# Two-layer encoder with latent attention, mLSTM, retention and feed-forward blocks

A Trainium2 kernel in Tile, and a series of changes to it. Each change is traced through the code, then its result is given.

The kernel runs `DEPTH = 2` encoder layers over 256 tokens of width 2048. `Stream` loads weight chunks in the order of `weight_plan`, and TensorE multiplies float32r high and low parts into PSUM tiles of tags `m` and `s`. The main code of `layer` issues the projections with `nat` and `stat`, and their evacuations place results in SBUF tiles that share tags such as `hlo`, `hhi` and `nat`. Attention heads, gates, convolutions and retention are generators that `pump` advances by at most two steps per call, each after the tasks listed in its `after`. `finish` runs a task to the end, and its prerequisites as far as its `after` asks, where the main code needs the result.

## The inputs

The reference program's inputs, by name, type and shape:

~~~text
x: float32 [1, 256, 2048]
positions: int32 [1, 256]
g_mix: float32 [2, 2048]
w_in: float32 [2, 2048, 4432]
b_gates: float32 [2, 16]
w_conv: float32 [2, 3, 1024]
g_ml_out: float32 [2, 512]
g_ret_out: float32 [2, 512]
g_q_norm: float32 [2, 512]
w_q_up: float32 [2, 512, 1536]
g_kv_norm: float32 [2, 256]
w_kv_up: float32 [2, 256, 2048]
w_out: float32 [2, 2048, 2048]
g_ffn: float32 [2, 2048]
w_ff1: float32 [2, 2048, 8192]
w_ff2: float32 [2, 8192, 2048]
g_final: float32 [2048]
~~~

## The kernel

This version passes the check below. Parts that the changes do not touch are left out, as marked.

~~~python
import math
from contextlib import ExitStack
import numpy as np
import concourse.bass as bass
import concourse.tile as tile
from concourse import mybir
from concourse._compat import with_exitstack
F32 = mybir.dt.float32
F32R = mybir.dt.float32r
I32 = mybir.dt.int32
AF = mybir.ActivationFunctionType
ALU = mybir.AluOpType
AX = mybir.AxisListType
PSUM = bass.MemoryType.PSUM
P = 128
S = 256
D = 2048
DEPTH = 2
KT = D // P
IN_W = 4432
FF = 4 * D
NGRP = 8
CH = 1024
EPS = 1e-6
NEG = -1e30
ML_SCALE = 128 ** -0.5
MLA_SCALE = 192 ** -0.5
NRAW = 4
NHL = 4
C_MASK = 0
C_DEC = 256
C_SC = 768
C_FREQ = 784
C_W = 816
G_MIX, G_FFN, G_ML, G_RET, G_Q, G_KV, W_CONV, B_GATE, PAR_W = 0, 16, 32, 36, 40, 44, 46, 70, 86
def weight_plan():
    plan = []
    def nat(key, l, mat, kts, c0, w):
        per = max(1, CH // w)
        if not plan:
            kts0, kts = kts[:2], kts[2:]
            chunks = [([k], c0, w) for k in kts0]
        else:
            chunks = []
        chunks += [(kts[i:i + per], c0, w) for i in range(0, len(kts), per)]
        plan.append((key, l, mat, chunks))
    def stat(key, l, mat, kts, tiles):
        per = CH // P
        pairs = [(t, k) for t in tiles for k in kts]
        chunks = [pairs[i:i + per] for i in range(0, len(pairs), per)]
        plan.append((key, l, mat, chunks))
    k16 = list(range(16))
    kout = [8, 9, 10, 11, 12, 13, 14, 15, 0, 1, 2, 3, 4, 5, 6, 7]
    for l in range(DEPTH):
        nat("c_q", l, "w_in", k16, 1024, 512)
        nat("c_kv", l, "w_in", k16, 1536, 336)
        nat("r_qk", l, "w_in", k16, 1872, 512)
        for h in range(0, 8, 4):
            stat(("kn", h), l, "w_kv_up", [0, 1], [h, h + 1, h + 2, h + 3])
        for b in range(2):
            nat(("v", b), l, "w_kv_up", [0, 1], 1024 + 512 * b, 512)
        for h in range(0, 8, 2):
            stat(("qn", h), l, "w_q_up", [0, 1, 2, 3], [h, h + 1])
        nat("qr", l, "w_q_up", [0, 1, 2, 3], 1024, 512)
        stat("ml_q", l, "w_in", k16, [0, 1, 2, 3])
        stat("ml_k", l, "w_in", k16, [4, 5, 6, 7])
        nat("ml_v", l, "w_in", k16, 2384, 512)
        nat("r_v", l, "w_in", k16, 2896, 512)
        nat("ml_o", l, "w_in", k16, 3408, 512)
        nat("r_g", l, "w_in", k16, 3920, 512)
        for part, kk in (("a", kout[:8]), ("b", kout[8:])):
            for b in range(2):
                nat(("out" + part, b), l, "w_out", kk, 512 * b, 512)
        for b in range(2, 4):
            nat(("out", b), l, "w_out", kout, 512 * b, 512)
        def ff1(g, i):
            f = g * 8 + 2 * i
            if g == 0 and i == 0:
                for half in range(2):
                    for t in range(2):
                        stat(("ff1", f + t, half), l, "w_ff1", k16[8 * half:8 * half + 8], [f + t])
            else:
                stat(("ff1", f), l, "w_ff1", k16, [f, f + 1])
        def ff2(g, b):
            nat(("ff2", g, b), l, "w_ff2", [g * 8 + i for i in range(8)], 512 * b, 512)
        for i in range(4):
            ff1(0, i)
# ... lines 88 to 93 left out
def chunk_width(chunk):
    if isinstance(chunk, tuple):
        return len(chunk[0]) * chunk[2]
    return len(chunk) * P
def in_columns():
    r = np.arange
    return np.concatenate([
        r(0, 1024), r(3600, 4112), r(4112, 4432), r(2048, 2064), r(2064, 2576),
        r(1024, 1536), r(2576, 3088), r(1536, 2048), r(3088, 3600)])
def q_up_columns():
    c = np.arange(1536).reshape(8, 192)
    return np.concatenate([c[:, :128].reshape(-1), c[:, 128:].reshape(-1)])
def kv_up_columns():
    c = np.arange(2048).reshape(8, 256)
    return np.concatenate([c[:, :128].reshape(-1), c[:, 128:].reshape(-1)])
def lay_out_weights(inputs):
    mats = {}
    for l in range(DEPTH):
        mats["w_in", l] = np.asarray(inputs["w_in"])[l][:, in_columns()]
        mats["w_q_up", l] = np.asarray(inputs["w_q_up"])[l][:, q_up_columns()]
        mats["w_kv_up", l] = np.asarray(inputs["w_kv_up"])[l][:, kv_up_columns()]
# ... lines 115 to 131 left out
                    dst[:, i * P:(i + 1) * P] = m[k][:, t * P:(t + 1) * P]
            off += P * w
    return flat
def constants():
    c = np.zeros((P, C_W), np.float64)
    s = np.arange(P)[:, None]
    l = np.arange(P)[None, :]
    fwd = np.where(s <= l, 0.0, NEG)
    bwd = np.where(s >= l, 0.0, NEG)
    c[:, C_MASK:C_MASK + 256] = np.concatenate([fwd, bwd], axis=1)
    gam = np.float32(1.0) - np.exp2(np.float32(-5.0) - np.arange(4, dtype=np.float32))
    lg = np.log(gam.astype(np.float64)).astype(np.float32).astype(np.float64)
    lr = lg[::-1]
    i = np.arange(P, dtype=np.float64)
    for h in range(4):
        dec = (np.where(s <= l, np.exp(np.where(s <= l, l - s, 0) * lg[h]), 0.0)
               + np.where(s >= l, np.exp(np.where(s >= l, s - l, 0) * lr[h]), 0.0))
        c[:, C_DEC + h * P:C_DEC + (h + 1) * P] = dec * 0.125
        c[:, C_SC + h] = np.exp((128 - i) * lr[h])
# ... lines 151 to 159 left out
        def cols(name):
            return np.asarray(inputs[name])[l].reshape(-1, P).T
# ... lines 162 to 172 left out
class Stream:
    def __init__(self, nc, pool, w, plan):
        self.nc, self.pool, self.w = nc, pool, w
        self.sizes = [chunk_width(c) for _, _, _, cs in plan for c in cs]
        self.offs = np.concatenate([[0], np.cumsum([P * s for s in self.sizes])]).tolist()
        self.raw, self.parts = {}, {}
        self.nload = self.nprep = 0
    def load(self, upto):
        while self.nload < min(upto, len(self.sizes)):
            i = self.nload
            f = self.sizes[i]
            t = self.pool.tile([P, CH], F32, name=f"wraw{i}", tag="wraw", bufs=NRAW)
            self.nc.sync.dma_start(
                out=t[:, :f], in_=self.w[self.offs[i]:self.offs[i + 1]].rearrange("(p f) -> p f", p=P))
            self.raw[i] = t
            self.nload += 1
    def prep(self, upto):
        while self.nprep < min(upto, len(self.sizes)):
# ... lines 191 to 194 left out
            hi = self.pool.tile([P, CH], F32R, name=f"whi{i}", tag="whi", bufs=NHL)
            lo = self.pool.tile([P, CH], F32R, name=f"wlo{i}", tag="wlo", bufs=NHL)
# ... lines 197 to 201 left out
    def get(self, i):
        self.prep(i + NHL - 1)
        self.parts.pop(i - 1, None)
        return self.parts[i]
@with_exitstack
def encoder_kernel(ctx: ExitStack, tc: tile.TileContext, xin, posin, w, par, const, gfin, out, dump=None):
    nc = tc.nc
    plan = weight_plan()
    one = ctx.enter_context(tc.tile_pool(name="one", bufs=1))
    wp = ctx.enter_context(tc.tile_pool(name="wp", bufs=4))
    ap = ctx.enter_context(tc.tile_pool(name="ap", bufs=1))
    sp = ctx.enter_context(tc.tile_pool(name="sp", bufs=2))
    pm = ctx.enter_context(tc.tile_pool(name="pm", bufs=4, space=PSUM))
    pside = ctx.enter_context(tc.tile_pool(name="pside", bufs=4, space=PSUM))
    dp = ctx.enter_context(tc.tile_pool(name="dp", bufs=2, space=bass.MemoryType.DRAM))
    ctx.enter_context(tc.manual_schedule())
    V, A, T = nc.vector, nc.scalar, nc.tensor
    ws = Stream(nc, wp, w, plan)
    cst = one.tile([P, C_W], F32, name="cst")
    head = one.tile([P, P + DEPTH * PAR_W], F32, name="head")
    pos = one.tile([P, 2], I32, name="pos")
    xx = one.tile([P, 2, D], F32, name="xx")
    x = [xx[:, t, :] for t in range(2)]
    xT = one.tile([P, KT, 2, S], F32R, name="xT")
    cosf = one.tile([P, 2, 64], F32, name="cosf")
    sinf = one.tile([P, 2, 64], F32, name="sinf")
    ss = one.tile([P, 2, 4], F32, name="ss")
    rs = one.tile([P, 2], F32, name="rs")
    rs2 = one.tile([P, 2], F32, name="rs2")
# ... lines 231 to 241 left out
    warm = sp.tile([P, 512], mybir.dt.bfloat16, name="warm", tag="junk", bufs=1)
    V.memset(warm, 0.0)
    wps = pm.tile([P, 512], F32, name="wps", tag="m")
    for _ in range(8):
        T.matmul(wps, lhsT=warm[:, :P], rhs=warm, start=True, stop=True)
    def bank(name):
        return pside.tile([P, 512], F32, name=name, tag="s")
    def sumsq(src, acc, width):
        junk = sp.tile([P, 512], mybir.dt.bfloat16, name="junk", tag="junk", bufs=1)
        A.activation(junk[:, :width], src, AF.Square, accum_out=acc)
    def rsqrt(dst, src, n, scale):
        nt = sp.tile([P, 3, n], F32, name="nt", tag=f"nt{n}", bufs=2 if n == 2 else 1)
# ... lines 254 to 263 left out
    def split(*items):
        for hi, lo, src, *g in items:
            A.activation(hi, src, AF.Copy, **({"scale": g[0]} if g else {}))
        for hi, lo, src, *g in items:
            if g:
                V.scalar_tensor_tensor(lo, src, g[0], hi.bitcast(F32), op0=ALU.mult, op1=ALU.subtract)
            else:
                V.tensor_tensor(lo, src, hi.bitcast(F32), op=ALU.subtract)
    def tr(dst, src, n=P):
        T.transpose(dst, src, ident[:n, :n])
    def mm(ps, lhsT, rhs, start=True, stop=True):
        T.matmul(ps, lhsT=lhsT, rhs=rhs, start=start, stop=stop)
    side = []
    now = [0.0]
    class Task:
        def __init__(self, gen, after, delay):
            self.gen, self.after, self.delay = gen, after, delay
            self.n, self.done, self.ready = 0, False, None
        def free(self):
            for d in self.after:
                d, n = d if isinstance(d, tuple) else (d, 1 << 30)
                if not d.done and d.n < n:
                    return False
            if self.ready is None:
                self.ready = now[0] + self.delay
            return True
        def step(self):
            try:
                w = next(self.gen)
                self.n += 1
                self.ready = now[0] + (1.0 if w is None else w)
            except StopIteration:
                self.done = True
                side.remove(self)
        def finish(self, n=1 << 30):
            for d in self.after:
                d, m = d if isinstance(d, tuple) else (d, 1 << 30)
                d.finish(m)
            while not self.done and self.n < n:
                self.step()
    def add(gen, after=(), delay=0.0):
        t = Task(gen, list(after), delay)
        side.append(t)
        return t
    def pump(us, most=2):
        now[0] += us
        for t in list(side):
            if most and t.free() and t.ready <= now[0]:
                t.step()
                most -= 1
    def finish(t):
        t.finish()
    chunk_no = [0]
    def nat_steps(chunks, ps, lh, ll, base, first, last):
# ... lines 318 to 333 left out
    def nat(chunks, lh, ll, evac):
        ps = [pm.tile([P, 512], F32, name="pm", tag="m") for _ in range(2)]
        nat_steps(chunks, ps, lh, ll, 0, True, True)
        evac(ps)
    def stat(chunks, kts, rh, rl, dst):
        for c in chunks:
            hi, lo = ws.get(chunk_no[0])
            for i, (t, k) in enumerate(c):
                whi, wlo = hi[:, i * P:(i + 1) * P], lo[:, i * P:(i + 1) * P]
                o = dst(t)
                ha, la = rh(k), rl(k)
                mm(o, whi, ha, k == kts[0], False)
                mm(o, whi, la, False, False)
                mm(o, wlo, ha, False, k == kts[-1])
                if i % 4 == 3:
                    pump(12 * 256 / 2400)
            chunk_no[0] += 1
    xt_task = {}
    def xboth(k):
        if k // 4 in xt_task:
            xt_task[k // 4].finish(1 + k % 4 // 2)
        return xT[:, k, :, :]
    def xh(k):
        return xboth(k)[:, 0, :]
    def xl(k):
        return xboth(k)[:, 1, :]
    def make_xT(b, g0, l, wait):
        for pr in range(2):
            ps = bank("xt")
            for j in range(2):
                k = 4 * b + 2 * pr + j
                for t in range(2):
                    tr(ps[:, j * S + t * P:j * S + (t + 1) * P], x[t][:, k * P:(k + 1) * P])
            k = 4 * b + 2 * pr
            split(*[(xT[:, k + j, 0, :], xT[:, k + j, 1, :], ps[:, j * S:(j + 1) * S],
                     prm[:, l, g0 + k + j:g0 + k + j + 1]) for j in range(2)])
            yield 0.8 if pr == 0 else wait
        for t in range(2):
            sumsq(x[t][:, b * 512:(b + 1) * 512], ss[:, t, b:b + 1], 512)
    def token_scale(square):
        tot = sp.tile([P, 2], F32, name="tot", tag="tot")
        V.tensor_reduce(tot, ss, axis=AX.X, op=ALU.add)
        yield from rsqrt(rs, tot, 2, 1.0 / D)
        if square:
            V.tensor_tensor(rs2, rs, rs, op=ALU.mult)
            return
        rows = dp.tile([2, P], F32, name="rs_rows")
        rsb = sp.tile([P, 2, P], F32, name="rsb", tag="rsb", bufs=1)
        scale_rows.append(rsb)
        yield 2.4
        nc.scalar.dma_start(out=rows.rearrange("t p -> p t"), in_=rs)
        yield 8.0
        nc.scalar.dma_start(out=rsb, in_=rows.unsqueeze(0).broadcast_to([P, 2, P]))
    def new_xT(b, g0, l, square, wait=0.8):
        xt_task[b] = add(make_xT(b, g0, l, wait), [(xt_task[b - 1], 2)] if b else [])
        if b == 3:
            xt_last[:] = [add(token_scale(square), xt_task.values(), 1.2)]
    xt_last = []
    scale_rows = []
    def rope_tables():
        TWO_PI = 2 * math.pi
        pf = sp.tile([P, 2], F32, name="pf", tag="pf", bufs=1)
        ang = sp.tile([P, 2, 32], F32, name="ang", tag="pT", bufs=1)
        kk = ap.tile([P, 2, 32], F32, name="kk", tag="kr")
        kh = sp.tile([P, 2, 32], F32, name="kh", tag="rp1", bufs=1)
        V.tensor_copy(pf, pos)
        freq = cst[:, C_FREQ:C_FREQ + 32]
        for t in range(2):
            V.tensor_scalar(ang[:, t, :], freq, pf[:, t:t + 1], None, op0=ALU.mult)
        magic = 1.5 * 2 ** 23
        yield 2.4
        V.tensor_scalar(kk, ang, 1.0 / TWO_PI, magic, op0=ALU.mult, op1=ALU.add)
        V.tensor_scalar(kk, kk, magic, None, op0=ALU.subtract)
        V.tensor_scalar(kh, kk, 1.0 / 2048, magic, op0=ALU.mult, op1=ALU.add)
        V.tensor_scalar(kh, kh, magic, 2048.0, op0=ALU.subtract, op1=ALU.mult)
        V.tensor_tensor(kk, kk, kh, op=ALU.subtract)
        yield
        rem = TWO_PI
        parts = []
        for _ in range(4):
            m, e = math.frexp(rem)
            q = math.ldexp(math.floor(m * 2 ** 11) / 2 ** 11, e)
            parts.append(q)
            rem -= q
        for q in parts:
            yield 2.4
            V.scalar_tensor_tensor(ang, kh, -q, ang, op0=ALU.mult, op1=ALU.add)
            V.scalar_tensor_tensor(ang, kk, -q, ang, op0=ALU.mult, op1=ALU.add)
        V.tensor_scalar(ang, ang, 3.1415925, -3.1415925, op0=ALU.min, op1=ALU.max)
        yield
        A.activation(sinf[:, :, 0:32], ang, AF.Sin)
        A.activation(kk, ang, AF.Sin, scale=0.5)
        V.tensor_scalar(sinf[:, :, 32:64], sinf[:, :, 0:32], -1.0, None, op0=ALU.mult)
        V.tensor_tensor(kk, kk, kk, op=ALU.mult)
        for i in range(2):
            V.tensor_scalar(cosf[:, :, i * 32:(i + 1) * 32], kk, -2.0, 1.0, op0=ALU.mult, op1=ALU.add)
        yield
    def rope(dst, src, t, n):
        t1 = sp.tile([P, 512], F32, name="rp1", tag="rp1", bufs=1)[:, :n * 64]
        t2 = ap.tile([P, 512], F32, name="rp2", tag="sgx")[:, :n * 64]
# ... lines 434 to 443 left out
    def hflat(tl):
        return tl.rearrange("p a b -> p (a b)")
    def layer(l):
        g = prm[:, l, :]
        L = {}
        def ev_cq(ps):
            L["cq"] = ap.tile([P, 2, 512], F32, name="cq", tag="nat", bufs=2)
            L["sq"] = sp.tile([P, 2, 2], F32, name="sq", tag="sq", bufs=1)
            for t in range(2):
                A.activation(L["cq"][:, t, :], ps[t], AF.Copy, scale=rs[:, t:t + 1])
                sumsq(L["cq"][:, t, :], L["sq"][:, 0, t:t + 1], 512)
        def cq_task():
            cq = L["cq"]
            L["chi"] = ap.tile([P, 6, S], F32R, name="chi", tag="hhi", bufs=2)
            L["clo"] = ap.tile([P, 6, S], F32R, name="clo", tag="hlo", bufs=2)
            r = sp.tile([P, 2], F32, name="rcq", tag="rcq", bufs=1)
            yield from rsqrt(r, L["sq"][:, 0, :], 2, 1.0 / 512)
            for t in range(2):
                V.tensor_scalar(cq[:, t, :], cq[:, t, :], r[:, t:t + 1], None, op0=ALU.mult)
            yield 5.0
            for pr in range(2):
                ps = bank("cqt")
                for j in range(2):
                    k = 2 * pr + j
                    for t in range(2):
                        tr(ps[:, j * S + t * P:j * S + (t + 1) * P], cq[:, t, k * P:(k + 1) * P])
                split(*[(L["chi"][:, k, :], L["clo"][:, k, :], ps[:, (k % 2) * S:(k % 2 + 1) * S],
                         g[:, G_Q + k:G_Q + k + 1]) for k in (2 * pr, 2 * pr + 1)])
                yield 1.5
        def ev_ckv(ps):
            L["ckv"] = ap.tile([P, 2, 512], F32, name="ckv", tag="nat", bufs=2)
            L["gt"] = sp.tile([P, 2, 16], F32, name="gt", tag="gt", bufs=1)
            for t in range(2):
                A.activation(L["ckv"][:, t, :320], ps[t][:, :320], AF.Copy, scale=rs[:, t:t + 1])
                V.scalar_tensor_tensor(L["gt"][:, t, :], ps[t][:, 320:336], rs[:, t:t + 1],
                                       g[:, B_GATE:B_GATE + 16], op0=ALU.mult, op1=ALU.add)
                sumsq(L["ckv"][:, t, :256], L["sq"][:, 1, t:t + 1], 256)
        def ckv_task():
            ckv = L["ckv"]
            r = sp.tile([P, 2], F32, name="rckv", tag="rckv", bufs=1)
            yield from rsqrt(r, L["sq"][:, 1, :], 2, 1.0 / 256)
            for t in range(2):
                V.tensor_scalar(ckv[:, t, :256], ckv[:, t, :256], r[:, t:t + 1], None, op0=ALU.mult)
            yield 4.0
            ps = bank("ckvt")
            for k in range(2):
                for t in range(2):
                    tr(ps[:, k * S + t * P:k * S + (t + 1) * P], ckv[:, t, k * P:(k + 1) * P])
            split(*[(L["chi"][:, 4 + k, :], L["clo"][:, 4 + k, :], ps[:, k * S:(k + 1) * S],
                     g[:, G_KV + k:G_KV + k + 1]) for k in range(2)])
            yield 1.0
            kr = ap.tile([P, 2, P], F32, name="kr", tag="kr")
            krh = L["krh"] = ap.tile([P, S], F32R, name="krh", tag="krh")
            krl = L["krl"] = ap.tile([P, S], F32R, name="krl", tag="krl")
            for t in range(2):
                rope(kr[:, t, :64], ckv[:, t, 256:320], t, 1)
                V.tensor_copy(kr[:, t, 64:], kr[:, t, :64])
            yield 3.0
            ps = bank("krt")
            for t in range(2):
                tr(ps[:, t * P:(t + 1) * P], kr[:, t, :])
            A.activation(krh, ps[:, :S], AF.Copy)
            V.tensor_tensor(krl[0:64, :], ps[0:64, :S], krh[0:64, :].bitcast(F32), op=ALU.subtract)
        def qr_task():
            qr = L["qr"]
            qd = ap.tile([P, 2, 8, 2, 64], F32, name="qd", tag="hlo", bufs=2)
# ... lines 510 to 514 left out
            qrT = L["qrT"] = ap.tile([P, 8, S], F32R, name="qrT", tag="hhi", bufs=2)
# ... lines 516 to 525 left out
        def mla_head(h):
            qT, kT, qrT, krh, krl, v = L["qT"], L["kT"], L["qrT"], L["krh"], L["krl"], L["v"]
            if h == 0:
                L["y1"] = (ap.tile([P, 8, S], F32R, name="yhi1", tag="hhi", bufs=2),
                           ap.tile([P, 8, S], F32R, name="ylo1", tag="hlo", bufs=2))
            yhi, ylo = L["y1"]
            ps = bank("sc")
            for t in range(2):
                tk = slice(t * P, (t + 1) * P)
                o = ps[:, t * S:(t + 1) * S]
                mm(o, qT[:, h, tk], kT[:, h, :], True, False)
                mm(o, qrT[:, h, tk], krh, False, False)
                mm(o, qrT[0:64, h, tk], krl[0:64, :], False, True)
            mx = sp.tile([P, 4], F32, name="mx", tag="mx")
            sm = sp.tile([P, 4], F32, name="sm", tag="sm")
            V.tensor_reduce(mx[:, 0:2], ps.rearrange("p (t k) -> p t k", t=2), axis=AX.X, op=ALU.max)
            V.tensor_scalar(mx[:, 2:4], mx[:, 0:2], -MLA_SCALE, None, op0=ALU.mult)
            yield 1.2
            pr = sp.tile([P, 2, S], F32, name="pr", tag="pr")
            for t in range(2):
                A.activation(pr[:, t, :], ps[:, t * S:(t + 1) * S], AF.Exp, scale=MLA_SCALE,
                             bias=mx[:, 2 + t:3 + t], accum_out=sm[:, t:t + 1])
            yield 1.2
            V.reciprocal(sm[:, 2:4], sm[:, 0:2])
            for t in range(2):
                V.tensor_scalar(pr[:, t, :], pr[:, t, :], sm[:, 2 + t:3 + t], None, op0=ALU.mult)
            yield 2.4
            ps = bank("pt")
            for k in range(2):
                for t in range(2):
                    tr(ps[:, k * S + t * P:k * S + (t + 1) * P], pr[:, t, k * P:(k + 1) * P])
            pT = sp.tile([P, 2, S], F32, name="pT", tag="pT", bufs=1)
            A.activation(hflat(pT), ps, AF.Copy)
            yield 1.2
            ps = bank("o")
            for k in range(2):
                mm(ps[:, :S], v[:, k, h * P:(h + 1) * P], pT[:, k, :], k == 0, k == 1)
            split((yhi[:, h, :], ylo[:, h, :], ps[:, :S]))
        def gate_task():
# ... lines 565 to 571 left out
            R = lambda n, w, tag: ap.tile([4, w], F32, name=n, tag=tag)
# ... lines 573 to 591 left out
            def seg(tl, d, ch):
                a = tl[:, d * S + ch * P:d * S + (ch + 1) * P]
                return a if d == 0 else a[:, ::-1]
# ... lines 595 to 606 left out
            sc = sp.tile([4, 4], F32, name="gsc", tag="gsc", bufs=1)
# ... lines 608 to 610 left out
            V.scalar_tensor_tensor(mnew, b[:, 127:385:257], NEG, mloc, op0=ALU.add, op1=ALU.max)
            V.tensor_scalar(wend[:, 0:128], c[:, 0:128], b[:, 127:128], None, op0=ALU.add)
            V.tensor_scalar(wend[:, 128:256], c[:, 384:512], b[:, 384:385], None, op0=ALU.add)
            yield 1.2
            V.tensor_scalar(m[:, 0:128], m[:, 0:128], NEG, None, op0=ALU.max)
            V.tensor_scalar(m[:, 128:256], m[:, 128:256], mnew[:, 0:1], None, op0=ALU.max)
            V.tensor_scalar(m[:, 256:384], m[:, 256:384], mnew[:, 1:2], None, op0=ALU.max)
            V.tensor_scalar(m[:, 384:512], m[:, 384:512], NEG, None, op0=ALU.max)
            V.tensor_tensor(ene, b, m, op=ALU.add)
            V.tensor_scalar(m, m, -1.0, None, op0=ALU.mult)
            L["Mx"] = dp.tile([4, 512], F32, name="mx_rows")
            yield 6.0
            nc.scalar.dma_start(out=L["Mx"], in_=m)
            A.activation(ene, ene, AF.Exp, scale=-1.0)
            yield 3.7
            ps = bank("gcol")
            for i in range(4):
                tr(ps[:, 4 * i:4 * i + 4], c[:, i * P:(i + 1) * P], 4)
                tr(ps[:, 16 + 4 * i:20 + 4 * i], ene[:, i * P:(i + 1) * P], 4)
            for d in range(2):
                tr(ps[:, 32 + 4 * d:36 + 4 * d], wend[:, d * P:(d + 1) * P], 4)
            L["col"] = sp.tile([P, 40], F32, name="col", tag="col", bufs=1)
            V.tensor_copy(L["col"], ps[:, :40])
        def ev_qk(i, pr, ps):
            if "mt" not in L:
                L["mt"] = ap.tile([P, 2, 4, S], F32, name="mt", tag="hlo", bufs=2)
            V.tensor_tensor(L["mt"][:, i, 2 * pr:2 * pr + 2, :], ps.rearrange("p (a b) -> p a b", a=2),
                            hflat(scale_rows[-1]).unsqueeze(1).broadcast_to([P, 2, S]), op=ALU.mult)
        def conv_task(i):
            xt = L["mt"][:, i]
            o = ap.tile([P, 4, S], F32, name="mqk", tag=f"mqk{i}")
            L["mT", i] = o
            for h in range(4):
                wc = g[:, W_CONV + (4 * i + h) * 3:W_CONV + (4 * i + h) * 3 + 3]
                oh, xh_ = o[:, h, :], xt[:, h, :]
                V.tensor_scalar(oh, xh_, wc[:, 1:2], None, op0=ALU.mult)
                V.scalar_tensor_tensor(oh[:, 1:S], xh_[:, 0:S - 1], wc[:, 0:1], oh[:, 1:S],
                                       op0=ALU.mult, op1=ALU.add)
                V.scalar_tensor_tensor(oh[:, 0:S - 1], xh_[:, 1:S], wc[:, 2:3], oh[:, 0:S - 1],
                                       op0=ALU.mult, op1=ALU.add)
                yield 1.2
            for j in range(2):
                sg = ap.tile([P, 512], F32, name="sg", tag="sgx")
                o2 = hflat(o[:, 2 * j:2 * j + 2, :])
                A.activation(sg, o2, AF.Sigmoid)
                yield 1.2
                V.scalar_tensor_tensor(o2, o2, ML_SCALE if i == 0 else 1.0, sg, op0=ALU.mult, op1=ALU.mult)
        def ev_mlv(ps):
            finish(gat)
            v = ap.tile([P, 2, 4, 129], F32, name="mlv", tag="mlv")
            L["mlv"] = v
            V.memset(v[:, :, :, 128:129].rearrange("p a b c -> p (a b c)"), 1.0)
            for t in range(2):
                A.activation(v[:, t, :, 0:128], ps[t].rearrange("p (h c) -> p h c", h=4), AF.Copy,
                             scale=rs[:, t:t + 1])
        def ml_head(h):
            qT, kT, v, col, mx = L["mT", 0], L["mT", 1], L["mlv"], L["col"], L["Mx"]
            if "hy" not in L:
                L["hy"] = ap.tile([P, 2, 2, 4, P], F32, name="hy", tag="big1")
                L["hs"] = sp.tile([P, 2, 4], F32, name="hs", tag="hs", bufs=1)
            hb, hs = L["hy"][:, 0], L["hs"]
            wt = sp.tile([P, 768], F32, name="wt", tag="pr")
            nc.scalar.dma_start(out=wt[:, :512], in_=mx[h:h + 1, :].broadcast_to([P, 512]))
            yield 4.0
            for i, j, d in ((4, 2, 1), (5, 1, 0), (0, 0, 0), (3, 3, 1)):
                V.tensor_tensor(wt[:, i * P:(i + 1) * P], wt[:, j * P:(j + 1) * P],
                                cst[:, C_MASK + d * P:C_MASK + (d + 1) * P], op=ALU.add)
            yield 2.4
            for i, cc in enumerate((0, 32, 36, 12, 8, 4)):
                A.activation(wt[:, i * P:(i + 1) * P], wt[:, i * P:(i + 1) * P], AF.Exp, bias=col[:, cc + h:cc + h + 1])
            yield 1.2
            ps = bank("st")
            for t in range(2):
                mm(ps[:, t * S:(t + 1) * S], kT[:, h, t * P:(t + 1) * P], qT[:, h, :], True, True)
            yield 1.2
            V.tensor_tensor(wt[:, :512], wt[:, :512], ps, op=ALU.mult)
            for i, o in ((4, 0), (5, 384)):
                V.tensor_tensor(wt[:, i * P:(i + 1) * P], wt[:, i * P:(i + 1) * P], ps[:, o:o + P], op=ALU.mult)
            yield 2.4
            pn = []
            for d, terms in enumerate((((0, 0, 0), (1, 0, 1), (1, 1, 5)), ((0, 0, 4), (0, 1, 2), (1, 1, 3)))):
                pn.append(bank("num"))
                for j, (l_, s_, i) in enumerate(terms):
                    mm(pn[d][:, l_ * 129:(l_ + 1) * 129], wt[:, i * P:(i + 1) * P], v[:, s_, h, :],
                       j == 0 or terms[j - 1][0] != l_, j == 2 or terms[j + 1][0] != l_)
                yield 1.2
            dn = sp.tile([P, 8], F32, name="dn", tag="dn")
            den, r = dn[:, 0:4], dn[:, 4:8]
            for d in range(2):
                V.tensor_copy(den[:, 2 * d:2 * d + 2], pn[d][:, 128:258:129])
            V.scalar_tensor_tensor(r, den, -1.0, den, op0=ALU.mult, op1=ALU.max)
            V.tensor_tensor(r, r, col[:, 16 + h:32:4], op=ALU.max)
            V.reciprocal(r, r)
            for t in range(2):
                V.tensor_scalar(hb[:, t, h, :], pn[0][:, t * 129:t * 129 + P], r[:, t:t + 1], None, op0=ALU.mult)
                V.scalar_tensor_tensor(hb[:, t, h, :], pn[1][:, t * 129:t * 129 + P], r[:, 2 + t:3 + t],
                                       hb[:, t, h, :], op0=ALU.mult, op1=ALU.add)
            yield 2.4
            for t in range(2):
                sumsq(hb[:, t, h, :], hs[:, t, h:h + 1], P)
        def ev_gate(name, silu):
            def ev(ps):
                o = ap.tile([P, 2, 512], F32, name=name, tag="nat", bufs=2)
                L[name] = o
                for t in range(2):
                    A.activation(o[:, t, :], ps[t], AF.Sigmoid, scale=rs[:, t:t + 1])
                    if silu:
                        V.scalar_tensor_tensor(o[:, t, :], ps[t], rs[:, t:t + 1], o[:, t, :],
                                               op0=ALU.mult, op1=ALU.mult)
            return ev
        def y0():
            if "y0" not in L:
                L["y0"] = (ap.tile([P, 8, S], F32R, name="yhi0", tag="hhi", bufs=2),
                           ap.tile([P, 8, S], F32R, name="ylo0", tag="hlo", bufs=2))
            return L["y0"]
        def head_out(src, stat_, gate, k0, g0):
            yhi, ylo = y0()
            r = sp.tile([P, 2, 4], F32, name="hr", tag="hr", bufs=1)
            yield from rsqrt(r.rearrange("p a b -> p (a b)"), stat_.rearrange("p a b -> p (a b)"), 8, 1.0 / P)
            yield 1.0
            for t in range(2):
# ... lines 732 to 734 left out
                yield 1.2 + t
            for pr in range(2):
                ps = bank("ht")
                for j in range(2):
                    h = 2 * pr + j
                    for t in range(2):
                        tr(ps[:, j * S + t * P:j * S + (t + 1) * P], src[:, t, h, :])
                split(*[(yhi[:, k0 + h, :], ylo[:, k0 + h, :], ps[:, (h % 2) * S:(h % 2 + 1) * S],
                         g[:, g0 + h:g0 + h + 1]) for h in (2 * pr, 2 * pr + 1)])
                yield 1.2
        def ev_rqk(ps):
            L["rqk"] = ap.tile([P, 2, 512], F32, name="rqk", tag="rqk")
            for t in range(2):
                A.activation(L["rqk"][:, t, :], ps[t], AF.Copy, scale=rs[:, t:t + 1])
        def rqk_task():
            for t in range(2):
                rope(L["rqk"][:, t, :], L["rqk"][:, t, :], t, 8)
                yield 2.5
        def ev_rv(ps):
            L["rv"] = ap.tile([P, 2, 512], F32, name="rv", tag="rv")
            for t in range(2):
                A.activation(L["rv"][:, t, :], ps[t], AF.Copy, scale=rs[:, t:t + 1])
        def ret_task():
            rqk, v = L["rqk"], L["rv"]
            sc = ap.tile([P, 2, 512], F32, name="rsc", tag="big3")
            for t in range(2):
                V.tensor_tensor(sc[:, t, :].rearrange("p (h c) -> p h c", c=64),
                                rqk[:, t, :].rearrange("p (h c) -> p h c", c=64),
                                cst[:, C_SC + 8 * t:C_SC + 8 * t + 8].unsqueeze(2).broadcast_to([P, 8, 64]),
                                op=ALU.mult)
                yield 1.2 + t
            rT = ap.tile([P, 6, S], F32, name="rT", tag="big2")
            for pr in range(3):
                ps = bank("rt")
                src = sc if pr == 2 else rqk
                for j in range(2):
                    cc = (pr % 2) * 256 + j * P
                    for t in range(2):
                        tr(ps[:, j * S + t * P:j * S + (t + 1) * P], src[:, t, cc:cc + P])
                A.activation(hflat(rT[:, 2 * pr:2 * pr + 2, :]), ps, AF.Copy)
                yield 1.2
            R = ap.tile([P, 2, 2, P], F32, name="rR", tag="sgx")
            for pair in range(2):
                ps = bank("rst")
                for d in range(2):
                    for j in range(2):
                        h = 2 * pair + j
                        mm(ps[:, (2 * d + j) * P:(2 * d + j + 1) * P],
                           sc[:, d, 256 + pair * P:256 + (pair + 1) * P], v[:, d, h * P:(h + 1) * P], True, True)
                for j in range(2):
                    hp = slice(j * 64, j * 64 + 64)
                    A.activation(R[hp, pair, :, :], ps[hp, :].rearrange("p (d j c) -> p d j c", d=2, j=2)[:, :, j, :],
                                 AF.Copy)
                yield 1.2
            L["rT"], L["rR"] = rT, R
            L["ys"] = sp.tile([P, 2, 4], F32, name="ys", tag="ys", bufs=1)
        def ret_head(h):
# ... lines 792 to 798 left out
            sd = sp.tile([P, 2, P], F32, name="sd", tag="pT", bufs=1)
            dec = cst[:, C_DEC + h * P:C_DEC + (h + 1) * P].unsqueeze(1).broadcast_to([P, 2, P])
            V.tensor_tensor(sd, ps[:, :S].rearrange("p (t c) -> p t c", t=2), dec, op=ALU.mult)
            yield 2.0
# ... lines 803 to 808 left out
            for t in range(2):
                sumsq(yb[:, t, h, :], ys[:, t, h:h + 1], P)
        it = iter([p for p in plan if p[1] == l])
        take = lambda: next(it)[3]
        chi = lambda o: (lambda k: L["chi"][:, o + k, :])
        clo = lambda o: (lambda k: L["clo"][:, o + k, :])
        nat(take(), xh, xl, ev_cq)
        cqt = add(cq_task(), delay=3.0)
        nat(take(), xh, xl, ev_ckv)
        ckt = add(ckv_task(), [(cqt, 1)] + tables, 2.0)
        gat = add(gate_task(), [(ckt, 4)], 1.0)
        nat(take(), xh, xl, ev_rqk)
        finish(ckt)
        L["qT"] = ap.tile([P, 8, S], F32, name="qT", tag="big1")
        L["kT"] = ap.tile([P, 8, S], F32, name="kT", tag="big2")
        L["v"] = ap.tile([P, 2, 1024], F32, name="v", tag="big3")
        for h in range(0, 8, 4):
            ps = [pm.tile([P, 512], F32, name="pm", tag="m") for _ in range(2)]
            stat(take(), [0, 1], chi(4), clo(4),
                 lambda t: ps[(t - h) // 2][:, (t - h) % 2 * S:((t - h) % 2 + 1) * S])
            for j in range(2):
                A.activation(hflat(L["kT"][:, h + 2 * j:h + 2 * j + 2, :]), ps[j], AF.Copy)
        for b in range(2):
            def ev_v(ps):
                for t in range(2):
                    A.activation(L["v"][:, t, b * 512:(b + 1) * 512], ps[t], AF.Copy)
            nat(take(), chi(4), clo(4), ev_v)
        for h in range(0, 8, 2):
            ps = pm.tile([P, 512], F32, name="pm", tag="m")
            stat(take(), [0, 1, 2, 3], chi(0), clo(0), lambda t: ps[:, (t - h) * S:(t - h + 1) * S])
            A.activation(hflat(L["qT"][:, h:h + 2, :]), ps, AF.Copy)
        def ev_qr(ps):
            L["qr"] = ap.tile([P, 2, 512], F32, name="qr", tag="nat", bufs=2)
            for t in range(2):
                A.activation(L["qr"][:, t, :], ps[t], AF.Copy)
        nat(take(), chi(0), clo(0), ev_qr)
        qrt = add(qr_task(), [ckt], 2.0)
        heads = []
        for h in range(8):
            dep = [qrt, ckt] if h == 0 else [(heads[-1], 2)] + heads[-2:-1]
            heads.append(add(mla_head(h), dep, 1.2))
        rqt = add(rqk_task(), heads[:1], 1.0)
        cv = []
        for i in range(2):
            chunks = take()
            pss = []
            for pr in range(2):
                ps = pm.tile([P, 512], F32, name="pm", tag="m")
                stat(chunks[4 * pr:4 * pr + 4], list(range(16)), xh, xl,
                     lambda t: ps[:, t % 2 * S:(t % 2 + 1) * S])
                pss.append(ps)
            finish(qrt)
            for pr in range(2):
                ev_qk(i, pr, pss[pr])
            cv.append(add(conv_task(i), [rqt, gat] + cv, 2.0))
        nat(take(), xh, xl, ev_mlv)
        mlh = []
        for h in range(4):
            dep = [cv[1], gat, heads[-1]] if h == 0 else [(mlh[-1], 3)] + [(t, 7) for t in mlh[-2:-1]]
            mlh.append(add(ml_head(h), dep, 2.0))
        nat(take(), xh, xl, ev_rv)
        ret = add(ret_task(), [rqt, cv[1], heads[-1]], 2.0)
        reth = []
        for h in range(4):
            reth.append(add(ret_head(h), [ret, (mlh[0], 2)] + reth[-1:]))
        def ev_so(ps):
            ev_gate("so", False)(ps)
        nat(take(), xh, xl, ev_so)
        mlo = add(late(lambda: head_out(L["hy"][:, 0], L["hs"], L["so"], 0, G_ML)), [mlh[-1]], 2.0)
        nat(take(), xh, xl, ev_gate("sg_r", True))
        reto = add(late(lambda: head_out(L["hy"][:, 1], L["ys"], L["sg_r"], 4, G_RET)), [mlo, reth[-1]], 2.0)
        def yh(k):
            finish(heads[k - 8] if k >= 8 else mlo if k < 4 else reto)
            return (L["y0"] if k < 8 else L["y1"])[0][:, k % 8, :]
        def yl(k):
            return (L["y0"] if k < 8 else L["y1"])[1][:, k % 8, :]
# ... lines 885 to 894 left out
        pss = [[pm.tile([P, 512], F32, name="pm", tag="m") for _ in range(2)] for _ in range(2)]
        for b in range(2):
            nat_steps(take(), pss[b], yh, yl, 0, True, False)
        for b in range(2):
            nat_steps(take(), pss[b], yh, yl, 0, False, True)
            ev_x(b)(pss[b])
            new_xT(b, G_FFN, l, True)
        for b in range(2, 4):
            nat(take(), yh, yl, ev_x(b))
            new_xT(b, G_FFN, l, True)
        hts = {}
        def ff_evac(f, ps):
            gi, i = divmod(f, 8)
            if i == 0:
                hts[gi] = (ap.tile([P, 8, S], F32R, name="hhi", tag="hhi", bufs=2),
                           ap.tile([P, 8, S], F32R, name="hlo", tag="hlo", bufs=2))
            hh, hl = hts[gi]
            r = sp.tile([P, S], F32, name="fr", tag="pr")
            q = sp.tile([P, S], F32, name="fq", tag="pT", bufs=1)
# ... lines 914 to 931 left out
        def ff1(gi, i):
            f = gi * 8 + 2 * i
            if gi == 0 and i == 0:
                ps = [bank("f") for _ in range(2)]
                for half in range(2):
                    for t in range(2):
                        ff_tile(ps[t], take()[0], half == 0, half == 1)
                        if half == 1:
                            ff_evac(f + t, ps[t])
            else:
                chunks = take()
                for t in range(2):
                    ps = bank("f")
# ... lines 945 to 947 left out
        def ff2(gi, b):
            hh, hl = hts[gi]
            lh, ll = lambda k: hh[:, k % 8, :], lambda k: hl[:, k % 8, :]
            if l == DEPTH - 1 and gi == NGRP - 1 and b == 3:
                last_block(take(), lh, ll)
                return
            if b == 0:
                finish(xt_last[-1])
            nat(take(), lh, ll, ev_x(b, rs2))
            if gi == NGRP - 1:
                if l + 1 < DEPTH:
# ... lines 959 to 968 left out
    def late(f):
        yield from f()
    fin = {}
    def final_part(b):
        if b == 0:
            fin["g"] = ap.tile([P, D], F32, name="gf", tag="big1")
# ... lines 975 to 982 left out
    def last_block(chunks, lh, ll):
# ... lines 984 to 988 left out
        sq = sp.tile([P, 2, 5], F32, name="sqf", tag="sqf", bufs=1)
        for t in range(2):
            tot, v, root = sq[:, t, 2:3], sq[:, t, 3:4], sq[:, t, 4:5]
            tk = slice(t * P, (t + 1) * P)
            for hf in range(2):
                cs = slice(hf * 256, hf * 256 + 256)
                xs = slice(1536 + hf * 256, 1792 + hf * 256)
                ps = pm.tile([P, 512], F32, name="pm", tag="m")
# ... lines 997 to 1045 left out
def kernel(**inputs):
# ... lines 1047 to 1050 left out
    for name, a in device_arrays(inputs).items():
        arrays[f"in_{name}_dram"] = a
        args.append(nc.dram_tensor(f"in_{name}_dram", a.shape, mybir.dt.from_np(a.dtype),
                                   kind="ExternalInput").ap())
    args.append(nc.dram_tensor("out_0_dram", (S, D), F32, kind="ExternalOutput").ap())
# ... lines 1056 to 1060 left out
~~~

## The check

Each version is built for the chip and then run in the instruction-level simulator with its race detector on. The run must end, and the outputs must be finite and agree with the reference within bounds. A version can fail by a data race (a PSUM bank conflict among them), a semaphore race, a deadlock, NaN or inf, wrong values, a read of memory that it has not written, or a refusal by the build. The simulator fills memory that was never written with NaN and refuses most reads of bytes that still belong to an earlier tile. Tile gives a tile its slot at its first write; tiles of one tag take their slots in the order in which the code first writes them, while other ready work may be reordered; a deadlock over slots is found when the kernel is built.

## Change 1, to the kernel above

~~~diff
--- before.py
+++ after.py
@@ -62,10 +62,10 @@
         for h in range(0, 8, 2):
             stat(("qn", h), l, "w_q_up", [0, 1, 2, 3], [h, h + 1])
         nat("qr", l, "w_q_up", [0, 1, 2, 3], 1024, 512)
+        nat("r_v", l, "w_in", k16, 2896, 512)
         stat("ml_q", l, "w_in", k16, [0, 1, 2, 3])
         stat("ml_k", l, "w_in", k16, [4, 5, 6, 7])
         nat("ml_v", l, "w_in", k16, 2384, 512)
-        nat("r_v", l, "w_in", k16, 2896, 512)
         nat("ml_o", l, "w_in", k16, 3408, 512)
         nat("r_g", l, "w_in", k16, 3920, 512)
         for part, kk in (("a", kout[:8]), ("b", kout[8:])):
@@ -815,8 +815,8 @@
         nat(take(), xh, xl, ev_cq)
         cqt = add(cq_task(), delay=3.0)
         nat(take(), xh, xl, ev_ckv)
-        ckt = add(ckv_task(), [(cqt, 1)] + tables, 2.0)
-        gat = add(gate_task(), [(ckt, 4)], 1.0)
+        ckt = add(ckv_task(), [cqt] + tables, 2.0)
+        gat = add(gate_task(), [ckt], 1.0)
         nat(take(), xh, xl, ev_rqk)
         finish(ckt)
         L["qT"] = ap.tile([P, 8, S], F32, name="qT", tag="big1")
@@ -847,26 +847,23 @@
         for h in range(8):
             dep = [qrt, ckt] if h == 0 else [(heads[-1], 2)] + heads[-2:-1]
             heads.append(add(mla_head(h), dep, 1.2))
-        rqt = add(rqk_task(), heads[:1], 1.0)
+        rqt = add(rqk_task(), heads[2:3], 1.0)
+        nat(take(), xh, xl, ev_rv)
+        finish(qrt)
         cv = []
         for i in range(2):
             chunks = take()
-            pss = []
             for pr in range(2):
                 ps = pm.tile([P, 512], F32, name="pm", tag="m")
                 stat(chunks[4 * pr:4 * pr + 4], list(range(16)), xh, xl,
                      lambda t: ps[:, t % 2 * S:(t % 2 + 1) * S])
-                pss.append(ps)
-            finish(qrt)
-            for pr in range(2):
-                ev_qk(i, pr, pss[pr])
+                ev_qk(i, pr, ps)
             cv.append(add(conv_task(i), [rqt, gat] + cv, 2.0))
         nat(take(), xh, xl, ev_mlv)
         mlh = []
         for h in range(4):
             dep = [cv[1], gat, heads[-1]] if h == 0 else [(mlh[-1], 3)] + [(t, 7) for t in mlh[-2:-1]]
             mlh.append(add(ml_head(h), dep, 2.0))
-        nat(take(), xh, xl, ev_rv)
         ret = add(ret_task(), [rqt, cv[1], heads[-1]], 2.0)
         reth = []
         for h in range(4):
~~~

This moves the `r_v` weights and their `nat` call ahead of `ml_q`, makes `ckv_task`, `gate_task` and `rqk_task` wait for later points, and evacuates each `ev_qk` pair at once after an earlier `finish(qrt)`. Two things are to be checked: whether `weight_plan` and the `take()` calls still agree in order, and whether first writes under tag `hlo` still follow an order in which each slot gets freed.

`take` is `lambda: next(it)[3]`, which ignores keys, so only plan order counts. `weight_plan` now lists `qr`, `r_v`, `ml_q`, `ml_k`, `ml_v`, `ml_o`, `r_g`. `layer` calls `nat` with `ev_qr`, then `ev_rv`, then the two `take()` calls of the `for i` loop, then `ev_mlv`, `ev_so` and the `sg_r` gate. The seven entries pair one to one, and `Stream` derives sizes and offsets from the same plan.

Tag `hlo` has two slots. `clo` is last read in the `nat` with `ev_qr`, and `qd` is a local of `qr_task`; both end before or inside `finish(qrt)`, which precedes every `ev_qk`. Two slots therefore serve `mt` and `ylo1` in either order. The next tile, `ylo0`, is written in `head_out`: `mlo` waits for `mlh[-1]`, and that chain starts at `mlh[0]`, which waits for `cv[1]`, the last reader of `mt`. A slot is free by then.

`conv_task` still lists `rqt`, so `rope` scratch and `sg` keep separate turns in `sgx`, and readers of the gates still list `gat`.

Verdict: it passes the check.

Result: the version passed the check.

## Change 2, to the kernel above

~~~diff
--- before.py
+++ after.py
@@ -856,10 +856,7 @@
                 ps = pm.tile([P, 512], F32, name="pm", tag="m")
                 stat(chunks[4 * pr:4 * pr + 4], list(range(16)), xh, xl,
                      lambda t: ps[:, t % 2 * S:(t % 2 + 1) * S])
-                pss.append(ps)
-            finish(qrt)
-            for pr in range(2):
-                ev_qk(i, pr, pss[pr])
+                ev_qk(i, pr, ps)
             cv.append(add(conv_task(i), [rqt, gat] + cv, 2.0))
         nat(take(), xh, xl, ev_mlv)
         mlh = []
~~~

This calls `ev_qk` directly after each pair's `stat`, and drops both the use of the `pss` list and the `finish(qrt)` that preceded the evacuations. Two things are to be checked: whether `qd` is still first written before `mt` in the `hlo` slots, and whether the `hlo` slot that `mt` takes can be released without waiting on work that itself needs `mt`.

`qd` is a local of `qr_task`, and `mt` is first written by `ev_qk` with `i` and `pr` equal to 0, now straight after four chunks of `ml_q`. Only `pump` moves `qrt` there. The slots allow both orders. Tag `hlo` has `bufs=2`, and the last reader of `clo` is `nat(take(), chi(0), clo(0), ev_qr)`, issued before `qrt` is added. With `clo` retired, `qd` takes one slot and `mt` the other, whichever is written first.

The write of `mt` waits for the `ml_q` matmuls, `scale_rows[-1]` and the readers of the earlier tile whose slot it takes; none of these reads `mt`. The next `hlo` tile, `ylo1`, is written by the `split` that ends `mla_head(0)`. `heads[0]` waits for `[qrt, ckt]`, so every access of `qd` is issued earlier, and `qd` and `ylo1` never need slots together. `mt` is last read by `conv_task(1)`, and `ylo0` comes only through `mlo`, `mlh[-1]` and `cv[1]`. At most two of these tiles are live, and each slot wait points at work already issued.

Verdict: it passes the check.

Result: the version passed the check.

## Change 3, on top of change 1

~~~diff
--- before.py
+++ after.py
@@ -138,7 +138,7 @@
     l = np.arange(P)[None, :]
     fwd = np.where(s <= l, 0.0, NEG)
     bwd = np.where(s >= l, 0.0, NEG)
-    c[:, C_MASK:C_MASK + 256] = np.concatenate([fwd, bwd], axis=1)
+    c[:, C_MASK:C_MASK + 512] = np.concatenate([fwd, 0 * fwd, 0 * bwd, bwd], axis=1)
     gam = np.float32(1.0) - np.exp2(np.float32(-5.0) - np.arange(4, dtype=np.float32))
     lg = np.log(gam.astype(np.float64)).astype(np.float32).astype(np.float64)
     lr = lg[::-1]
~~~

This widens the mask written by `constants` from 256 to 512 columns, laid out as `fwd`, two zero blocks and `bwd`, while the code in `ml_head` stays the same. Two things are to be checked: whether columns 256 to 767 of `cst` hold the decay tables that `ret_head` reads at `C_DEC`, and whether the block `ml_head` reads for `d` equal to 1 holds the backward mask.

`C_MASK` is 0 and `C_DEC` is 256, so the new assignment fills columns 0 to 511. Further down in `constants`, the loop over four heads writes `c[:, C_DEC + h * P:C_DEC + (h + 1) * P]`, which is columns 256 to 767. The second zero block and `bwd` are thereby overwritten by the decay tables of heads 0 and 1. `ret_head` finds its tables whole at `C_DEC`.

`ml_head` reads `cst` at `C_MASK + d * P`, so `d` equal to 1 means columns 128 to 255. In the version it starts from, these hold `bwd`; now they hold `0 * fwd`, which is zero everywhere. Blocks 4 and 3 of `wt` add this mask, and the terms `(0, 0, 4)` and `(1, 1, 3)` make them the two diagonal blocks of the backward direction.

Without `NEG`, the 128 * 127 / 2 = 8128 entries with `s < l` in each block keep an exponential weight in place of 0. They enter `pn[1]`, both its numerators and its denominator column, then `hb`, `y0` and the output projection. All four heads mix in tokens that the backward pass must exclude, so the output values are wrong.

Verdict: it gives wrong values.

Result: the version gave wrong values.

~~~text
output 0 (1, 256, 2048): relative error 8.715e-01 (under 2e-2 is asked for); farthest at (0, 242, 1051): 63.32949447631836 for -46.78691101074219
~~~
